# A change to a kernel

A Trainium2 kernel in raw Bass. Each change is traced through the code before it is run; then its result is given, and at the end why.

## The inputs

From the reference program:

~~~python
D_MODEL = 1024
BATCH = 1
SEQ = 1024
DEPTH = 1
DEC_BATCH = 1
DEC_SEQ = 64
PAST_LEN = 2048
CHUNK = 64
N_META = 16
EPS = 1e-6
D_POOL = D_MODEL // 2
POOL_WINDOWS = (2, 4, 8, 16)
N_POOL_GROUPS = len(POOL_WINDOWS)
POOL_GROUP_DIM = D_POOL // N_POOL_GROUPS
POOL_PAD = max(POOL_WINDOWS) - 1
GLA_HEADS = 4
GLA_DK = D_MODEL // 16
GLA_DV = D_MODEL // 8
D_QK = GLA_HEADS * GLA_DK
D_V = GLA_HEADS * GLA_DV
GATE_RANK = 16
GATE_TAU = 16.0
D_MIX = D_POOL + D_V
IN_SPLITS = (D_POOL, D_POOL + D_QK, D_POOL + 2 * D_QK, D_POOL + 2 * D_QK + D_V, D_POOL + 2 * D_QK + 2 * D_V)
D_IN = D_POOL + 2 * D_QK + 2 * D_V + GATE_RANK
N_GROUPS = 4
EXPERTS_PER_GROUP = 8
N_EXPERTS = N_GROUPS * EXPERTS_PER_GROUP
D_EXPERT = D_MODEL // 2
MOE_BLOCK = 128
kernel_name = 'hybrid_pool_gla_hiermoe_stream_step'
_drawn_inputs = setup_inputs
def setup_inputs(seed: int = 0) -> dict:
    key = jax.random.key(seed)
    ks = jax.random.split(key, 24)
    n = lambda i, shape: jax.random.normal(ks[i], shape, jnp.float32)
    return {
        'x_prompt': n(0, (BATCH, SEQ, D_MODEL)),
        'x_sample': n(1, (DEC_BATCH, DEC_SEQ, D_MODEL)),
        'state_pool': n(2, (DEPTH, DEC_BATCH, POOL_PAD, D_POOL)),
        'state_gla': n(3, (DEPTH, DEC_BATCH, GLA_HEADS, GLA_DK, GLA_DV)),
        'meta_tokens': n(4, (N_META, D_MODEL)),
        'norm_mix': 1.0 + 0.02 * n(5, (DEPTH, D_MODEL)),
        'w_in': n(6, (DEPTH, D_MODEL, D_IN)) * D_MODEL ** -0.5,
        'w_gate_up': n(7, (DEPTH, GATE_RANK, D_QK)) * GATE_RANK ** -0.5,
        'b_gate': 0.1 * n(8, (DEPTH, D_QK)),
        'w_pool': n(9, (DEPTH, N_POOL_GROUPS, POOL_GROUP_DIM, POOL_GROUP_DIM)) * POOL_GROUP_DIM ** -0.5,
        'pool_scale': 1.0 + 0.02 * n(10, (DEPTH, D_POOL)),
        'gla_norm': 1.0 + 0.02 * n(11, (DEPTH, D_V)),
        'w_out': n(12, (DEPTH, D_MIX, D_MODEL)) * D_MIX ** -0.5,
        'norm_ffn': 1.0 + 0.02 * n(13, (DEPTH, D_MODEL)),
        'w_router_group': n(14, (DEPTH, D_MODEL, N_GROUPS)) * D_MODEL ** -0.5,
        'b_router_group': 0.01 * n(15, (DEPTH, N_GROUPS)),
        'w_router_expert': n(16, (DEPTH, D_MODEL, N_EXPERTS)) * D_MODEL ** -0.5,
        'b_router_expert': 0.01 * n(17, (DEPTH, N_EXPERTS)),
        'w_expert_gate': n(18, (DEPTH, N_EXPERTS, D_MODEL, D_EXPERT)) * D_MODEL ** -0.5,
        'w_expert_up': n(19, (DEPTH, N_EXPERTS, D_MODEL, D_EXPERT)) * D_MODEL ** -0.5,
        'w_expert_down': n(20, (DEPTH, N_EXPERTS, D_EXPERT, D_MODEL)) * D_EXPERT ** -0.5,
        'norm_final': 1.0 + 0.02 * n(21, (D_MODEL,)),
    }
def setup_inputs(seed=0):
    import zlib
    import numpy as np
    out = dict(_drawn_inputs(seed))
    spreads = {}
    factors = {'gla_norm': 8.667,
     'b_router_group': 64.0,
     'b_router_expert': 5.051,
     'norm_final': 7.523,
     'pool_scale': 5.149,
     'norm_ffn': 2.994}
    for name, (base, spread) in spreads.items():
        noise = np.random.default_rng([zlib.crc32(name.encode()), seed]).standard_normal(out[name].shape)
        drawn = base * np.exp(spread * noise) if base else spread * noise
        out[name] = __import__('jax').numpy.asarray(drawn.astype(out[name].dtype))
    for name, factor in factors.items():
        out[name] = (out[name] * factor).astype(out[name].dtype)
    return out
~~~

## The kernel

This version passes the check below. Parts that the changes do not touch are left out, as marked.

~~~python
from contextlib import ExitStack
import concourse.bass as bass
from concourse import mybir
import numpy as np
F32 = mybir.dt.float32
BF16 = mybir.dt.bfloat16
I32 = mybir.dt.int32
ALU = mybir.AluOpType
ACT = mybir.ActivationFunctionType
AX = mybir.AxisListType
P = 128
D = 1024
KD = D // P
SEQ = 1024
SAMPLE = 64
# ... lines 16 to 18 left out
TILES = (SAMPLE + PADS + META + SEQ) // P
# ... lines 20 to 32 left out
D_IN = D_POOL + 2 * D_QK + 2 * D_V + RANK
# ... lines 34 to 36 left out
NE = GROUPS * PER_GROUP
FF = D // 2
KF = FF // P
NL = GROUPS + NE
BLOCK = 96
TOKENS = SAMPLE + META + SEQ
PICKS = 2
EXTRA_PER_E = (TOKENS - 1) // BLOCK
# ... lines 45 to 51 stand in the diff
ROW, OWN_W, HALF_RMS, OTHER_E = range(4)
VALS = 4
# ... lines 54 to 61 stand in the diff
REST = D // 4
REST_AT = [(6, 0), (7, 0), (6, REST)]
assert TGS * TG == BLOCK == P - TG and 2 * OWN + REST == D
_WIDTHS = [("ident", P), ("keep", PAIRS * P), ("causal", P), ("before", P), ("count_fix", NG * META),
           ("iota_block", BLOCK), ("iota_e", NE), ("first_g", GROUPS), ("first_e", PER_GROUP), ("pick", PICKS),
           ("valid", 1), ("block_edge", EXTRA_PER_E), ("out_row", TILES), ("tile_row", TILES), ("iota_x", EXTRA), ("edge_x", EXTRA)]
# ... lines 68 to 96 left out
def wait_parted(eng, sem, value, parted):
    eng.wait_ge(sem, value)
    if not isinstance(value, int):
        eng.sem_inc(parted, 1)
class Steps:
    def __init__(self, eng, sem):
        self.eng, self.sem, self.per, self.n, self.base = eng, sem, None, 0, 0
    def begin(self, i):
# ... lines 105 to 111 left out
    def then(self, ins):
        self(ins)
        self.settle()
    def end(self):
        assert self.per in (None, self.n)
        self.per = self.n
def build(nc, x_all, state_pool, state_gla, norm_mix, w_in, w_gate_up, b_gate, w_pool, pool_scale, gla_norm, w_out,
# ... lines 119 to 126 stand in the diff
        def sem(name):
            return ctx.enter_context(nc.semaphore(name))
        bank = [ctx.enter_context(nc.psum_tensor(f"bank{n}", [P, 512], F32)) for n in range(8)]
# ... lines 130 to 132 left out
        arena = sb("arena", [P, KD * D_IN + KD * D])
        w_in_sb = arena[:, 0:KD * D_IN].rearrange("p (k n) -> p k n", k=KD)
        w_out_sb = arena[:, KD * D_IN:KD * D_IN + KD * D].rearrange("p (k n) -> p k n", k=KD)
# ... lines 136 to 157 left out
        h_all = sb("h_all", [P, TILES, D])
# ... lines 159 to 213 left out
        rms_all = sb("rms_all", [P, TILES])
        rank_all = sb("rank_all", [P, TILES, PICKS])
# ... lines 216 to 227 stand in the diff
        is_e = free_work[:, at[0]:at[1]].rearrange("p (n e) -> p n e", e=NE)
        own_x = free_work[:, at[1]:at[2]].rearrange("p (n e) -> p n e", e=NE)
# ... lines 230 to 244 left out
        ye = [v_spare[0:BLOCK, :], hs[0:BLOCK, :, :].rearrange("p k n -> p (k n)")]
        NH = KF * BLOCK
        assert NH <= 3 * P
        rows_idx = [sb(f"rows_idx{b}", [BLOCK, 1], I32) for b in range(2)]
        pick_idx = [sb(f"pick_idx{b}", [BLOCK, 1], I32) for b in range(2)]
        now_w = [sb(f"now_w{b}", [BLOCK, 2]) for b in range(2)]
# ... lines 251 to 260 stand in the diff
        x_hi = sb("x_hi", [P, EXTRA])
        x_at = sb("x_at", [P, 4])
# ... lines 263 to 266 left out
        def lot(n):
            return arena[:, n * D:(n + 1) * D]
# ... lines 269 to 273 left out
        fss = sb("fss", [P, TILES])
# ... lines 275 to 296 left out
        ye_stored = [sem(f"ye_stored{b}") for b in range(2)]
# ... lines 298 to 307 left out
        def _(sp):
            x_tiles = x_all.rearrange("(t p) n -> p t n", p=P)
            sp.dma_start(h_all[:, 0, :], x_tiles[:, 0, :]).then_inc(s["x0_in"], 16)
# ... lines 311 to 328 left out
            with nc.allow_non_contiguous_dma("vectors of a few elements per partition"):
# ... lines 330 to 338 left out
                sp.dma_start(h_all[:, 1, :], x_tiles[:, 1, :]).then_inc(s["x1_in"], 16)
                load_w_in("w_v_in", V0, R0)
            sp.dma_start(w_out_sb, w_out.rearrange("(k p) n -> p k n", p=P)).then_inc(s["w_out_in"], 16)
# ... lines 342 to 349 stand in the diff
                    sp.dma_start(gla_sample[2 * p:2 * p + 2].rearrange("h k v -> (h k) v"), s_sample[:, p, :]).then_inc(s["outs_stored"], 16)
            def load_weights(t, b):
                e = 2 * t + b
                sp.dma_start(wg[b], w_eg[bass.ds(e * D, D), :].rearrange("(p k) n -> p k n", k=KD)).then_inc(g_in[b], 16)
                if isinstance(t, int) and b == 1:
                    sp.wait_ge(s["pe_wout"], TILES)
                if not isinstance(t, int):
                    sp.wait_ge(s["pe_u2"], 2 * (e - 1))
                sp.dma_start(wu[b], w_eu[bass.ds(e * D, D), :].rearrange("(p k) n -> p k n", k=KD)).then_inc(u_in[b], 16)
                if not isinstance(t, int):
                    sp.wait_ge(s["pe_d"], e - 1)
                sp.dma_start(wd[b], w_ed[bass.ds(e * FF, FF), :].rearrange("(k p) n -> p k n", p=P)).then_inc(d_in[b], 16)
# ... lines 362 to 371 left out
            sp.dma_start(g_fin, norm_final.partition_broadcast(P)).then_inc(s["g_fin_in"], 16)
            with sp.Fori(1, FIRST_LATE // 2) as t:
                for b in range(2):
                    sp.wait_ge(s["pe_g"], 2 * t + b - 1)
                    load_weights(t, b)
            def load_tile(i):
                r = OUT_ROWS[i]
                for k, y in ((0, t1[i]), (1, t2[i])):
                    at_row = (k * TILES + i) * P
                    sp.dma_start(y[0:r, :], y_dram[at_row:at_row + r, :]).then_inc(y_in[i], 16)
            def load_late(e, part):
                b = e % 2
                if part == "g":
                    sp.wait_ge(s["pe_g"], e - 1)
                    sp.dma_start(wg[b], w_eg[e * D:(e + 1) * D, :].rearrange("(p k) n -> p k n", k=KD)).then_inc(g_in[b], 16)
                elif part == "u":
                    sp.wait_ge(s["pe_u2"], 2 * (e - 1))
                    sp.dma_start(wu[b], w_eu[e * D:(e + 1) * D, :].rearrange("(p k) n -> p k n", k=KD)).then_inc(u_in[b], 16)
                else:
                    sp.wait_ge(s["pe_d"], e - 1)
                    sp.dma_start(wd[b], w_ed[e * FF:(e + 1) * FF, :].rearrange("(k p) n -> p k n", p=P)).then_inc(d_in[b], 16)
# ... lines 393 to 418 stand in the diff
            sp.wait_ge(s["pe_d"], NE)
            with sp.If(n_x > 0):
                sp.wait_ge(s["t_normed"], TILES)
                sp.wait_ge(s["t_out"], 16 * (TILES - 2))
                with sp.Fori(0, EXTRA) as n:
                    with sp.If(n < n_x):
                        e = sp.value_load(steer[0:1, bass.ds(n + 1, 1)], min_val=0, max_val=NE - 1)
                        sp.dma_start(wg[0], w_eg[bass.ds(e * D, D), :].rearrange("(p k) n -> p k n", k=KD)).then_inc(s["x_w"], 16)
                        sp.dma_start(wu[0], w_eu[bass.ds(e * D, D), :].rearrange("(p k) n -> p k n", k=KD)).then_inc(s["x_w"], 16)
                        sp.dma_start(wd[0], w_ed[bass.ds(e * FF, FF), :].rearrange("(k p) n -> p k n", p=P)).then_inc(s["x_w"], 16)
                        wait_parted(sp, s["x_stored"], 16 * n + 16, s["parted"])
                for b in range(2):
                    sp.wait_ge(ye_stored[b], 16 * (NE // 2))
                for i in range(TILES):
                    r = OUT_ROWS[i]
                    for k, y in ((0, y1[i]), (1, y2[i])):
                        at_row = (k * TILES + i) * P
                        sp.dma_start(y[0:r, :], y_dram[at_row:at_row + r, :]).then_inc(y_in[i], 16)
                    sp.dma_start(h_x[i][0:r, :], hn_dram[i * P:i * P + r, :]).then_inc(y_in[i], 16)
            for b in range(2):
                sp.wait_ge(ye_stored[b], 16 * (NE // 2))
            sp.wait_ge(s["prompt_out"], 16 * LATE)
            sp.wait_ge(s["sample_out"], 16 * LATE)
            sp.wait_ge(s["t_out0"], 16)
            sp.wait_ge(s["t_out1"], 16)
# ... lines 444 to 446 left out
        def _(pool):
# ... lines 448 to 464 left out
            windows(0)
            with pool.Fori(1, TILES) as i:
# ... lines 467 to 473 stand in the diff
                wait_parted(pool, s["row_idx_ready"], e + 1, s["parted"])
                nc.gpsimd.indirect_dma_start(rows[b], None, hn_dram, bass.IndirectOffsetOnAxis(ap=rows_idx[b][:, :], axis=0),
                                             bounds_check=PICK_ROWS - 1, oob_is_err=False).then_inc(rows_in[b], 16)
            def fetch_rows(t, b):
                wait_parted(pool, s["pe_eT"], 2 * t + b - 1, s["parted"])
                wait_parted(pool, s["half_ready"], 2 * t + b - 1, s["parted"])
                gather(t, b)
            def scatter(t, b, first=False):
# ... lines 482 to 523 stand in the diff
            pool.wait_ge(s["idx_added"], TILES + 1)
            slot_values(0, 0)
            slot_values(0, 1)
            fetch_rows(1, 0)
            scatter(0, 0, first=True)
            slot_values(1, 0)
            fetch_rows(1, 1)
            scatter(0, 1, first=True)
# ... lines 532 to 537 left out
            t = FIRST_LATE // 2
            fetch_rows(t, 0)
            scatter(t - 1, 0)
            slot_values(t, 0)
            fetch_rows(t, 1)
            scatter(t - 1, 1)
            slot_values(t, 1)
# ... lines 545 to 578 stand in the diff
            n_x = pool.value_load(steer[0:1, 0:1], min_val=0, max_val=EXTRA)
            pool.wait_ge(s["x_idx_ready"], 1)
            pool.wait_ge(s["pe_eT"], NE)
            pool.wait_ge(s["half_ready"], NE)
            with pool.If(n_x > 0):
# ... lines 584 to 595 stand in the diff
                    pool.wait_ge(y_in[i], 16 * (2 * PICKS + 1))
                    for k, y in ((0, y1[i]), (1, y2[i])):
                        nc.gpsimd.indirect_dma_start(y, None, y_late, bass.IndirectOffsetOnAxis(ap=late_xi[:, k, i:i + 1], axis=0),
                                                     bounds_check=PICK_ROWS - 1, oob_is_err=False).then_inc(s["x_late"], 16)
                for i in range(TILES):
                    pool.wait_ge(s["t_normed"], TILES + i + 1)
                    r = OUT_ROWS[i]
                    where = bass.IndirectOffsetOnAxis(ap=out_xi[0:r, i:i + 1], axis=0)
                    nc.gpsimd.indirect_dma_start(y_prompt if i else y_sample, where, y2[i][0:r, :], None,
                                                 bounds_check=(SEQ if i else SAMPLE) - 1, oob_is_err=False).then_inc(s["x_out"], 16)
                pool.wait_ge(s["x_out"], 16 * TILES)
        @block.scalar
        def _(act):
# ... lines 609 to 611 left out
            once = Steps(act, s["act_once"])
            final = Steps(act, s["act_fin"])
            def rstd(steps, x, squares, out):
# ... lines 615 to 617 left out
                wait_parted(act, steps.sem, steps.base + steps.n, s["parted"])
            def x_scale(steps, i, first=False):
                x = h_all[:, bass.ds(i, 1), :]
                if not first:
                    wait_parted(act, s["pe_xT"], 2 * i, s["parted"])
                rstd(steps, x.rearrange("p a n -> p (a n)"), xs[:, :, :].rearrange("p k n -> p (k n)"), xss[:, 0:1])
                A(xs[:, :, :], x.rearrange("t a (p k) -> t (a k) p", k=KD), ACT.Copy, scale=xss[:, 0:1]).then_inc(s["xs_ready"], 1)
            def scale_w_out(a, b):
                for k in range(a, b):
                    A(w_out_sb[:, k, :], w_out_sb[:, k, :], ACT.Copy, scale=mix_scale[:, k:k + 1]).then_inc(s["w_out_scaled"], 1)
# ... lines 628 to 632 left out
            def front_gates(i, first=False):
# ... lines 634 to 644 left out
                A(dec[:, :], dec[:, :], ACT.Exp, scale=1.0 / TAU).then_inc(s["edec_ready"], 1)
# ... lines 646 to 653 left out
            def front_r(i, first=False):
# ... lines 655 to 657 left out
                A(er[:, :, :].rearrange("p h n -> p (h n)"), bank[5][:, :], ACT.Exp, scale=-1.0).then_inc(s["er_ready"], 1)
# ... lines 659 to 663 left out
            def front_end(i, first=False):
# ... lines 665 to 673 left out
                for r in range(2):
                    A(osq[:, r::2, :], o_of(r), ACT.Square).then_inc(s["osq_ready"], 1)
# ... lines 676 to 682 stand in the diff
                h = h_all[:, bass.ds(j, 1), :]
                rstd(back, h.rearrange("p a n -> p (a n)"), hs[:, :, :].rearrange("p k n -> p (k n)"), hss[:, 0:1])
                A(hs[:, :, :], h.rearrange("t a (p k) -> t (a k) p", k=KD), ACT.Copy, scale=hss[:, 0:1]).then_inc(s["hs_ready"], 1)
                act.wait_ge(s["hs_ready"], j + 1)
                for k in range(PICKS):
                    act.dma_start(hn_dram[bass.ds(k * TILES * P + j * P, P), :], hs[:, :, :].rearrange("p k n -> p (k n)")).then_inc(s["hn_stored"], 16)
            def back_o(j):
# ... lines 690 to 692 left out
                A(flat, flat, ACT.Exp, scale=-0.5).then_inc(s["rs_ready"], 1)
            def back_router(j):
                act.wait_ge(s["logits_ready"], j + 1)
                A(eG[:, :], dG[:, :], ACT.Exp, accum_out=rt[:, 8:9]).then_inc(s["rexp_ready"], 1)
# ... lines 697 to 743 left out
            def expert_sig(t, b, first=False):
                e = 2 * t + b
                act.wait_ge(s["pe_g"], e + 1)
                if not (first and b == 0):
                    act.wait_ge(s["hid_ready"], 2 * e)
                A(sig[:, 0:NH], bank[2 + b][:, 0:NH], ACT.Exp, scale=-1.0).then_inc(s["sig_ready"], 1)
            def expert_half(t, b, first=False):
                e = 2 * t + b
                act.wait_ge(s["now_ready"], e + 1)
                act.wait_ge(rows_in[b], 16 * t + 16)
                if not (first and b == 0):
                    act.wait_ge(s["folded"], e)
                A(natural(h_half), turned(rows[b]), ACT.Copy, scale=now_w[b][:, 1:2]).then_inc(s["half_ready"], 1)
            def expert_out(t, b, first=False):
                e = 2 * t + b
                act.wait_ge(s["pe_d"], e + 1)
                if not first:
                    act.wait_ge(ye_stored[b], 16 * t)
                for half in range(2):
                    A(ye[b][:, half * OWN:(half + 1) * OWN], bank[6 + half][0:BLOCK, 0:OWN], ACT.Copy).then_inc(s["ye_ready"], 1)
                for g, (n, c) in enumerate(REST_AT):
                    A(ye[b][g * TG:(g + 1) * TG, 2 * OWN:D], bank[n][BLOCK:P, c:c + REST], ACT.Copy).then_inc(s["ye_ready"], 1)
            def expert(t, b, first=False):
                expert_sig(t, b, first)
                expert_half(t, b, first)
                expert_out(t, b, first)
            def slot_rms(e):
# ... lines 771 to 784 stand in the diff
            expert(0, 0, True)
            expert(0, 1, True)
            expert(1, 0)
            expert(1, 1)
            with act.Fori(2, FIRST_LATE // 2) as t:
# ... lines 790 to 818 stand in the diff
            n_x = act.value_load(steer[0:1, 0:1], min_val=0, max_val=EXTRA)
            act.wait_ge(s["hid_ready"], 2 * NE)
            act.wait_ge(ye_stored[0], 16 * (NE // 2))
            with act.If(n_x > 0):
                with act.Fori(0, EXTRA) as n:
                    with act.If(n < n_x):
                        act.wait_ge(s["x_pe"], 4 * n + 2)
                        A(sig[:, 0:NH], bank[2][:, 0:NH], ACT.Exp, scale=-1.0).then_inc(s["x_act"], 1)
                        act.wait_ge(s["x_pe"], 4 * n + 4)
                        for half in range(2):
                            A(ye[0][:, half * OWN:(half + 1) * OWN], bank[6 + half][0:BLOCK, 0:OWN], ACT.Copy).then_inc(s["x_act"], 1)
                        for g, (m, c) in enumerate(REST_AT):
                            A(ye[0][g * TG:(g + 1) * TG, 2 * OWN:D], bank[m][BLOCK:P, c:c + REST], ACT.Copy).then_inc(s["x_act"], 1)
                        wait_parted(act, s["x_stored"], 16 * n + 16, s["parted"])
                x_final = tail
                for i in range(TILES):
                    act.wait_ge(s["t_added"], TILES + i + 1)
# ... lines 836 to 838 left out
                    A(fss[0:r, i:i + 1], fss[0:r, i:i + 1], ACT.Exp, scale=-0.5).then_inc(s["t_rstd"], 1)
        @block.vector
        def _(dve):
# ... lines 842 to 845 left out
            once = Steps(dve, s["dve_once"])
# ... lines 847 to 851 left out
            V.tensor_copy(before_bf[:, :], con("before")).then_inc(s["setup_dve"], 1)
# ... lines 853 to 1098 left out
            rank.begin(j)
            def first_rows():
                dve.wait_ge(s["idx_added"], TILES)
                dve.wait_ge(s["pe_idx"], TILES)
                V.tensor_tensor(idx_i[:, :], slot_of[:, ROW, :], bank[7][0:BLOCK, 192:192 + NE], ALU.add).then_inc(s["idx_ready"], 1)
            back_rank(j, last=first_rows)
# ... lines 1105 to 1117 stand in the diff
                st(V.tensor_scalar(second, pick, half, half, ALU.is_ge, ALU.mult))
# ... lines 1119 to 1129 stand in the diff
                st(V.tensor_reduce(top_rank[:, :], rank_all[:, :, :], AX.X, ALU.max))
                st(V.tensor_reduce(top_e[:, :], e_all[:, :, :], AX.X, ALU.max))
                st(V.tensor_scalar(top_e[:, :], top_e[:, :], float(FIRST_LATE), float(NO_ROW), ALU.is_ge, ALU.mult))
                st(V.tensor_tensor(top_e[:, :], top_e[:, :], con("out_row"), ALU.add))
                st(V.tensor_scalar(top_rank[:, :], top_rank[:, :], float(BLOCK), float(NO_ROW), ALU.is_ge, ALU.mult))
                st(V.tensor_tensor(top_e[:, :], top_e[:, :], top_rank[:, :], ALU.add))
                st(V.memset(fss[:, :], 0.0))
                V.tensor_copy(out_i[:, :], top_e[:, :]).then_inc(s["idx_t_ready"], 1)
            moe = Steps(dve, s["dve_moe"])
            def rows_turned(e, b):
                for half in range(2):
                    dve.wait_ge(s["pe_eT"], e + 1)
                    k = slice(half * KD // 2, (half + 1) * KD // 2)
                    V.tensor_tensor(rowsT[b][:, k, :], bank[half][:, 0:4 * BLOCK].rearrange("p (k n) -> p k n", n=BLOCK),
                                    g_ffn[:, k].unsqueeze(2).to_broadcast([P, KD // 2, BLOCK]), ALU.mult).then_inc(s["eT_ready"], 1)
            def fold(t, b):
                e = 2 * t + b
                dve.wait_ge(s["ye_ready"], YE_STEPS * (e + 1))
                dve.wait_ge(s["half_ready"], e + 1)
                V.scalar_tensor_tensor(out=ye[b], in0=ye[b], scalar=now_w[b][:, 0:1], in1=h_half,
                                       op0=ALU.mult, op1=ALU.add).then_inc(s["folded"], 1)
            def expert(t, b, last=False, begin=None):
                e = 2 * t + b
                if not (isinstance(t, int) and e == 0):
                    fold(t - 1 + b, 1 - b)
                if begin:
                    begin()
                moe.begin(e)
                dve.wait_ge(s["sig_ready"], e + 1)
                moe.then(V.tensor_scalar(gs[:, 0:NH], sig[:, 0:NH], 1.0, None, ALU.add))
                moe.then(V.reciprocal(gs[:, 0:NH], gs[:, 0:NH]))
                moe.then(V.tensor_tensor(gs[:, 0:NH], bank[2 + b][:, 0:NH], gs[:, 0:NH], ALU.mult))
                for half in range(2):
                    dve.wait_ge(s["pe_u2"], 2 * e + half + 1)
                    part = slice(half * NH // 2, (half + 1) * NH // 2)
                    V.tensor_tensor(hid[b][:, part], bank[4 + half][:, 0:NH // 2], gs[:, part], ALU.mult).then_inc(s["hid_ready"], 1)
                moe.end()
# ... lines 1167 to 1183 stand in the diff
                r = OUT_ROWS[i]
                V.tensor_tensor(t1[i][0:r, :], t1[i][0:r, :], t2[i][0:r, :], ALU.add).then_inc(s["t_added"], 1)
# ... lines 1186 to 1192 stand in the diff
            expert(0, 1)
            def slots():
                st = once.then
                st(V.tensor_tensor(over[:, :, :], counts[:, :].unsqueeze(2).to_broadcast([P, NE, EXTRA_PER_E]),
                                   con("block_edge").unsqueeze(1).to_broadcast([P, NE, EXTRA_PER_E]), ALU.is_gt))
# ... lines 1198 to 1216 left out
                st(V.tensor_scalar(x_of[:, :], x_of[:, :], float(NE - 1), None, ALU.min))
                V.tensor_copy(steer[0:1, 1:], x_of[0:1, :]).then_inc(s["slots_ready"], 1)
            slots()
            expert(1, 0)
            places()
            expert(1, 1)
            with dve.Fori(2, FIRST_LATE // 2) as t:
                expert(t, 0)
# ... lines 1225 to 1257 stand in the diff
            dve.wait_ge(s["slots_ready"], 1)
            n_x = dve.value_load(steer[0:1, 0:1], min_val=0, max_val=EXTRA)
            xt = Steps(dve, s["x_tab_dve"])
            once.then(V.tensor_copy(token[:, :], con("pick")))
            once.then(V.memset(idx_xf[:, :], float(NO_ROW)))
            def table(n, k):
                xt.begin(n)
# ... lines 1265 to 1275 left out
                st(V.tensor_tensor(idx_xf[:, :], idx_xf[:, :], bank[7][0:BLOCK, 0:EXTRA], ALU.add))
                xt.end()
            with dve.If(n_x > 0):
                xt.per = TABLE_STEPS
                with dve.Fori(0, TILES) as i:
                    for k in range(PICKS):
# ... lines 1282 to 1287 stand in the diff
            with dve.If(n_x > 0):
                with dve.Fori(0, EXTRA) as n:
                    with dve.If(n < n_x):
                        c = X_STEPS * n + TILES
                        st = [0]
                        def step(ins):
                            ins.then_inc(s["x_dve"], 1)
                            st[0] += 1
                            wait_parted(dve, s["x_dve"], c + st[0], s["parted"])
# ... lines 1297 to 1307 left out
                final = Steps(dve, s["dve_fin"])
                def combine(i):
# ... lines 1310 to 1316 left out
                    V.scalar_tensor_tensor(out=a, in0=b, scalar=gate_all[0:r, i, 1:2], in1=a, op0=ALU.mult, op1=ALU.add).then_inc(s["t_added"], 1)
                def normalize(i):
                    dve.wait_ge(s["t_rstd"], TILES + i + 1)
# ... lines 1320 to 1349 left out
        def _(pe):
# ... lines 1351 to 1466 left out
            def project_out(j, last=False):
                pe.wait_ge(s["mixo_ready"], j + 1)
                pe.wait_ge(s["w_out_scaled"], KD)
                for n in range(2):
                    for k in range(KD):
                        done = mm(bank[n][:, :], mixT[:, k, :], w_out_sb[:, k, n * 512:(n + 1) * 512], start=k == 0, stop=k == KD - 1)
# ... lines 1473 to 1574 left out
            def down(b):
# ... lines 1576 to 1582 left out
                def rest(k, g):
# ... lines 1584 to 1593 left out
            def expert(t, b, last=False):
                e = 2 * t + b
                pe.wait_ge(s["eT_ready"], 2 * e + 2)
                pe.wait_ge(g_in[b], 16 * t + 16)
                up(bank[2 + b], wg[b], b).then_inc(s["pe_g"], 1)
                pe.wait_ge(u_in[b], 16 * t + 16)
                for half in range(2):
                    up(bank[4 + half], wu[b], b, HALVES[half]).then_inc(s["pe_u2"], 1)
                if not last:
                    turn_rows(e + 1, 1 - b, 16 * (t + b) + 16)
                pe.wait_ge(d_in[b], 16 * t + 16)
                pe.wait_ge(s["hid_ready"], 2 * e + 2)
                if not (isinstance(t, int) and e == 0):
                    pe.wait_ge(s["ye_ready"], YE_STEPS * e)
                down(b).then_inc(s["pe_d"], 1)
# ... lines 1609 to 1681 left out
~~~

## The check

Each version is built for the chip and then run in the instruction-level simulator with its race detector on. The run must end, and the outputs must be finite and agree with the reference within bounds. A version can fail by a data race, a semaphore race, a deadlock, NaN or inf, wrong values, a read of memory that it has not written, or a refusal by the build. The simulator fills memory that was never written with NaN and refuses most reads of bytes that still belong to an earlier tile.

## Change 1, to the kernel above

~~~diff
--- before.py
+++ after.py
@@ -45,7 +45,7 @@
 EXTRA = (PICKS * TOKENS - 1) // BLOCK
 PICK_ROWS = PICKS * TILES * P
 OUT_ROWS = [SAMPLE] + [P] * (TILES - 1)
-NO_ROW = 4096
+NO_ROW = 8192
 SPREAD = 16
 RUN = BLOCK // SPREAD
 BIG = 3.0e38
@@ -54,8 +54,8 @@
 MISSED = 64
 LATE = 4
 FIRST_LATE = NE - LATE
-OTHER_AT, LATE_AT, PROMPT_AT, SAMPLE_AT = range(4)
-EARLY_TILES = 4
+OTHER_AT, PROMPT_AT, SAMPLE_AT = range(3)
+EARLY_TILES = 3
 TG = 32
 TGS = BLOCK // TG
 OWN = 3 * D // 8
@@ -119,8 +119,8 @@
           norm_ffn, w_router, b_router, w_eg, w_eu, w_ed, norm_final, const,
           y_prompt, y_sample, pool_prompt, gla_prompt, pool_sample, gla_sample):
     hn_dram = nc.dram_tensor("hn_rows", (PICK_ROWS, D), F32, kind="Internal").ap()
-    y_dram = nc.dram_tensor("pick_rows", (PICK_ROWS, D), F32, kind="Internal").ap()
-    y_late = nc.dram_tensor("late_rows", (PICK_ROWS, D), F32, kind="Internal").ap()
+    y_all = nc.dram_tensor("pick_rows", (2 * PICK_ROWS, D), F32, kind="Internal").ap()
+    y_late, y_dram = y_all[0:PICK_ROWS, :], y_all[PICK_ROWS:, :]
     with ExitStack() as ctx:
         def sb(name, shape, dt=F32):
             return ctx.enter_context(nc.sbuf_tensor(name, shape, dt))
@@ -216,12 +216,14 @@
         e_all = sb("e_all", [P, TILES, PICKS])
         gate_all = sb("gate_all", [P, TILES, PICKS])
         slot_of = sb("slot_of", [BLOCK, VALS, NE])
-        at_t = sb("at_t", [BLOCK, 6, LATE])
-        idx_t = sb("idx_t", [BLOCK, 4, LATE], I32)
+        at_t = sb("at_t", [BLOCK, 5, LATE])
+        idx_t = sb("idx_t", [BLOCK, 3, LATE], I32)
         top_rank = sb("top_rank", [P, TILES])
         top_e = sb("top_e", [P, TILES])
         out_i = sb("out_i", [P, TILES], I32)
         idx_i = sb("idx_i", [BLOCK, NE], I32)
+        idx_y = sb("idx_y", [BLOCK, NE], I32)
+        idx_xy = sb("idx_xy", [BLOCK, EXTRA], I32)
         NP = TILES * PICKS
         free_work = gate_work[:, :, :, :].rearrange("p s a n -> p (s a n)")
         at = [0, NP * NE, NP * NE + EXTRA * NE]
@@ -251,10 +253,10 @@
         slot_rstd = [sb(f"slot_rstd{b}", [BLOCK, 1]) for b in range(2)]
         g_fin = h_all[:, 0, :]
         h_half = h_all[0:BLOCK, 1, :]
-        other = h_all[0:BLOCK, 2, :]
-        done = [h_all[0:BLOCK, 3 + b, :] for b in range(2)]
-        t1 = [h_all[:, 5 + 2 * (i % 2), :] if i < EARLY_TILES else arena[:, 2 * (i - EARLY_TILES) * D:(2 * (i - EARLY_TILES) + 1) * D] for i in range(TILES)]
-        t2 = [h_all[:, 6 + 2 * (i % 2), :] if i < EARLY_TILES else arena[:, (2 * (i - EARLY_TILES) + 1) * D:(2 * (i - EARLY_TILES) + 2) * D] for i in range(TILES)]
+        done = [h_all[0:BLOCK, n, :] for n in (2, 3, 6, 7)]
+        t1 = [h_all[:, 6 + i, :] if i < EARLY_TILES else arena[:, 2 * (i - EARLY_TILES) * D:(2 * (i - EARLY_TILES) + 1) * D] for i in range(TILES)]
+        t2 = [h_all[:, 4 + i % 2, :] if i < EARLY_TILES else arena[:, (2 * (i - EARLY_TILES) + 1) * D:(2 * (i - EARLY_TILES) + 2) * D] for i in range(TILES)]
+        squares = [h_all[:, 1, :] if i < EARLY_TILES else t2[i] for i in range(TILES)]
         idx_xf = sb("idx_xf", [BLOCK, EXTRA])
         idx_xi = sb("idx_xi", [BLOCK, EXTRA], I32)
         x_lo = sb("x_lo", [P, EXTRA])
@@ -342,8 +344,7 @@
             sp.dma_start(h_all[:, 2:, :], x_tiles[:, 2:, :]).then_inc(s["x_rest_in"], 16)
             sp.wait_ge(s["setup_pool"], 4)
             flat_hs = hs[:, :, :].rearrange("p k n -> p (k n)")
-            for stored in (y_dram, y_late):
-                sp.dma_start(stored.rearrange("(r p) n -> p r n", p=P), flat_hs.unsqueeze(1).to_broadcast([P, PICK_ROWS // P, D])).then_inc(s["zeros_stored"], 16)
+            sp.dma_start(y_all.rearrange("(r p) n -> p r n", p=P), flat_hs.unsqueeze(1).to_broadcast([P, 2 * PICK_ROWS // P, D])).then_inc(s["zeros_stored"], 16)
             sp.wait_ge(s["s_sample_ready"], 1)
             with nc.allow_non_contiguous_dma("state of the sample"):
                 for p in range(PAIRS):
@@ -393,26 +394,26 @@
             for e in (FIRST_LATE, FIRST_LATE + 1):
                 for part in "gud":
                     load_late(e, part)
+            load_late(NE - 2, "g")
             for b in range(2):
                 sp.wait_ge(ye_stored[b], 16 * (FIRST_LATE // 2))
             load_tile(0)
+            load_late(NE - 2, "u")
             load_tile(1)
-            load_late(NE - 2, "g")
-            load_late(NE - 2, "u")
-            sp.wait_ge(s["t_out0"], 16)
+            load_late(NE - 2, "d")
+            load_late(NE - 1, "g")
+            load_late(NE - 1, "u")
+            sp.wait_ge(s["t_added"], 1)
             load_tile(2)
-            load_late(NE - 2, "d")
-            sp.wait_ge(s["t_out1"], 16)
+            load_late(NE - 1, "d")
+            sp.wait_ge(s["pe_g"], NE - 1)
             load_tile(3)
-            for part in "gud":
-                load_late(NE - 1, part)
-            sp.wait_ge(s["pe_g"], NE - 1)
             load_tile(4)
+            sp.wait_ge(s["pe_u2"], 2 * (NE - 1))
             load_tile(5)
-            sp.wait_ge(s["pe_u2"], 2 * (NE - 1))
             load_tile(6)
+            sp.wait_ge(s["pe_d"], NE - 1)
             load_tile(7)
-            sp.wait_ge(s["pe_d"], NE - 1)
             load_tile(8)
             sp.wait_ge(s["slots_ready"], 1)
             n_x = sp.value_load(steer[0:1, 0:1], min_val=0, max_val=EXTRA)
@@ -467,7 +468,7 @@
                 windows(i)
             pool.wait_ge(s["idx_ready"], 1)
             pool.wait_ge(s["hn_stored"], 16 * PICKS * TILES)
-            pool.wait_ge(s["zeros_stored"], 32)
+            pool.wait_ge(s["zeros_stored"], 16)
             def gather(t, b):
                 e = 2 * t + b
                 nc.gpsimd.tensor_copy(rows_idx[b][:, :], idx_i[:, bass.ds(e, 1)]).then_inc(s["row_idx_ready"], 1)
@@ -482,42 +483,36 @@
                 e = 2 * t + b
                 if not first:
                     wait_parted(pool, ye_stored[b], 16 * t, s["parted"])
-                nc.gpsimd.tensor_copy(pick_idx[b][:, :], idx_i[:, bass.ds(e, 1)]).then_inc(s["pick_idx_ready"], 1)
+                nc.gpsimd.tensor_copy(pick_idx[b][:, :], idx_y[:, bass.ds(e, 1)]).then_inc(s["pick_idx_ready"], 1)
                 wait_parted(pool, s["pick_idx_ready"], e + 1, s["parted"])
                 wait_parted(pool, s["folded"], e + 1, s["parted"])
-                into = y_late if isinstance(t, int) and e >= FIRST_LATE else y_dram
+                into = y_late if isinstance(t, int) and e >= FIRST_LATE else y_all
                 nc.gpsimd.indirect_dma_start(into, bass.IndirectOffsetOnAxis(ap=pick_idx[b][:, :], axis=0), ye[b], None,
-                                             bounds_check=PICK_ROWS - 1, oob_is_err=False).then_inc(ye_stored[b], 16)
+                                             bounds_check=(1 if into is y_late else 2) * PICK_ROWS - 1, oob_is_err=False).then_inc(ye_stored[b], 16)
             def slot_values(t, b):
                 e = 2 * t + b
                 nc.gpsimd.tensor_copy(now_w[b][:, :].unsqueeze(2), slot_of[:, OWN_W:HALF_RMS + 1, bass.ds(e, 1)]).then_inc(s["now_ready"], 1)
             def fetch_other(e):
-                c = (e - 1) % 2
-                pool.wait_ge(ye_stored[c], 16 * ((e - 1) // 2 + 1))
-                if e > FIRST_LATE:
-                    pool.wait_ge(s["fin_ready"], e - FIRST_LATE)
+                pool.wait_ge(ye_stored[(e - 1) % 2], 16 * ((e - 1) // 2 + 1))
+                if e >= FIRST_LATE + 2:
+                    pool.wait_ge(s["t_out0" if e == FIRST_LATE + 2 else "t_out1"], 16)
                 at = idx_t[:, OTHER_AT, e - FIRST_LATE:e - FIRST_LATE + 1]
-                nc.gpsimd.indirect_dma_start(other, None, y_dram, bass.IndirectOffsetOnAxis(ap=at, axis=0),
-                                             bounds_check=PICK_ROWS - 1, oob_is_err=False).then_inc(s["other_in"], 16)
-            def fetch_late(e):
-                pool.wait_ge(s["other_in"], 16 * (2 * (e - FIRST_LATE)))
-                at = idx_t[:, LATE_AT, e - FIRST_LATE:e - FIRST_LATE + 1]
-                nc.gpsimd.indirect_dma_start(other, None, y_late, bass.IndirectOffsetOnAxis(ap=at, axis=0),
-                                             bounds_check=PICK_ROWS - 1, oob_is_err=False).then_inc(s["other_in"], 16)
+                nc.gpsimd.indirect_dma_start(done[e - FIRST_LATE], None, y_all, bass.IndirectOffsetOnAxis(ap=at, axis=0),
+                                             bounds_check=2 * PICK_ROWS - 1, oob_is_err=False).then_inc(s["other_in"], 16)
             def put_prompt(e):
                 pool.wait_ge(s["done_ready"], e - FIRST_LATE + 1)
                 at = idx_t[:, PROMPT_AT, e - FIRST_LATE:e - FIRST_LATE + 1]
-                nc.gpsimd.indirect_dma_start(y_prompt, bass.IndirectOffsetOnAxis(ap=at, axis=0), done[e % 2], None,
+                nc.gpsimd.indirect_dma_start(y_prompt, bass.IndirectOffsetOnAxis(ap=at, axis=0), done[e - FIRST_LATE], None,
                                              bounds_check=SEQ - 1, oob_is_err=False).then_inc(s["prompt_out"], 16)
             def put_sample(e):
                 pool.wait_ge(s["done_ready"], e - FIRST_LATE + 1)
                 at = idx_t[:, SAMPLE_AT, e - FIRST_LATE:e - FIRST_LATE + 1]
-                nc.gpsimd.indirect_dma_start(y_sample, bass.IndirectOffsetOnAxis(ap=at, axis=0), done[e % 2], None,
+                nc.gpsimd.indirect_dma_start(y_sample, bass.IndirectOffsetOnAxis(ap=at, axis=0), done[e - FIRST_LATE], None,
                                              bounds_check=SAMPLE - 1, oob_is_err=False).then_inc(s["sample_out"], 16)
             def put_tile(i):
                 pool.wait_ge(s["t_normed"], i + 1)
                 r = OUT_ROWS[i]
-                nc.gpsimd.indirect_dma_start(y_prompt if i else y_sample, bass.IndirectOffsetOnAxis(ap=out_i[0:r, i:i + 1], axis=0), t2[i][0:r, :], None,
+                nc.gpsimd.indirect_dma_start(y_prompt if i else y_sample, bass.IndirectOffsetOnAxis(ap=out_i[0:r, i:i + 1], axis=0), t1[i][0:r, :], None,
                                              bounds_check=(SEQ if i else SAMPLE) - 1, oob_is_err=False).then_inc(s["t_out0" if i == 0 else "t_out1" if i == 1 else "t_out"], 16)
             gather(0, 0)
             gather(0, 1)
@@ -545,34 +540,31 @@
             pool.wait_ge(s["idx_t_ready"], 1)
             fetch_rows(t + 1, 0)
             fetch_other(28)
-            put_tile(0)
             scatter(t, 0)
             slot_values(t + 1, 0)
-            put_tile(1)
             fetch_rows(t + 1, 1)
             fetch_other(29)
-            put_prompt(28)
-            fetch_late(29)
-            put_tile(2)
+            put_tile(0)
             scatter(t, 1)
             slot_values(t + 1, 1)
+            put_tile(1)
+            fetch_other(30)
+            put_prompt(28)
             put_sample(28)
-            fetch_other(30)
+            put_tile(2)
+            scatter(t + 1, 0)
+            fetch_other(31)
             put_prompt(29)
-            fetch_late(30)
+            put_sample(29)
             put_tile(3)
-            scatter(t + 1, 0)
-            put_sample(29)
-            fetch_other(31)
+            put_tile(4)
+            scatter(t + 1, 1)
             put_prompt(30)
-            fetch_late(31)
-            put_tile(4)
             put_sample(30)
             put_tile(5)
-            scatter(t + 1, 1)
-            put_tile(6)
             put_prompt(31)
             put_sample(31)
+            put_tile(6)
             put_tile(7)
             put_tile(8)
             pool.wait_ge(s["slots_ready"], 1)
@@ -584,12 +576,13 @@
                 with pool.Fori(0, EXTRA) as n:
                     with pool.If(n < n_x):
                         nc.gpsimd.tensor_copy(rows_idx[0][:, :], idx_xi[:, bass.ds(n, 1)]).then_inc(s["x_pool"], 1)
-                        wait_parted(pool, s["x_pool"], n + 1, s["parted"])
+                        nc.gpsimd.tensor_copy(pick_idx[0][:, :], idx_xy[:, bass.ds(n, 1)]).then_inc(s["x_pool"], 1)
+                        wait_parted(pool, s["x_pool"], 2 * n + 2, s["parted"])
                         nc.gpsimd.indirect_dma_start(rows[0], None, hn_dram, bass.IndirectOffsetOnAxis(ap=rows_idx[0][:, :], axis=0),
                                                      bounds_check=PICK_ROWS - 1, oob_is_err=False).then_inc(s["x_rows"], 16)
                         wait_parted(pool, s["x_act"], (1 + YE_STEPS) * (n + 1), s["parted"])
-                        nc.gpsimd.indirect_dma_start(y_dram, bass.IndirectOffsetOnAxis(ap=rows_idx[0][:, :], axis=0), ye[0], None,
-                                                     bounds_check=PICK_ROWS - 1, oob_is_err=False).then_inc(s["x_stored"], 16)
+                        nc.gpsimd.indirect_dma_start(y_all, bass.IndirectOffsetOnAxis(ap=pick_idx[0][:, :], axis=0), ye[0], None,
+                                                     bounds_check=2 * PICK_ROWS - 1, oob_is_err=False).then_inc(s["x_stored"], 16)
                         wait_parted(pool, s["x_stored"], 16 * n + 16, s["parted"])
                 pool.wait_ge(s["x_places"], 1)
                 for i in range(TILES):
@@ -676,7 +669,7 @@
             def back_h(j, first=False):
                 act.wait_ge(s["h_added"], j + 1)
                 if first:
-                    act.wait_ge(s["zeros_stored"], 32)
+                    act.wait_ge(s["zeros_stored"], 16)
                 if not first:
                     act.wait_ge(s["pe_hT"], 2 * j)
                     wait_parted(act, s["hn_stored"], 16 * PICKS * j, s["parted"])
@@ -771,14 +764,14 @@
                 final.begin(e - FIRST_LATE)
                 b = e % 2
                 act.wait_ge(s["fin_ready"], e - FIRST_LATE + 1)
-                final.then(A(h_half, done[b], ACT.Square, scale=D ** -0.5, accum_out=slot_rstd[b][:, :]))
+                final.then(A(h_half, done[e - FIRST_LATE], ACT.Square, scale=D ** -0.5, accum_out=slot_rstd[b][:, :]))
                 final.then(A(slot_rstd[b][:, :], slot_rstd[b][:, :], ACT.Ln, bias=eps[0:BLOCK, 0:1]))
                 A(slot_rstd[b][:, :], slot_rstd[b][:, :], ACT.Exp, scale=-0.5).then_inc(s["frstd_ready"], 1)
             tail = Steps(act, s["act_x"])
             def tile_rms(i):
                 act.wait_ge(s["t_added"], i + 1)
                 r = OUT_ROWS[i]
-                tail.then(A(t2[i][0:r, :], t1[i][0:r, :], ACT.Square, scale=D ** -0.5, accum_out=fss[0:r, i:i + 1]))
+                tail.then(A(squares[i][0:r, :], t1[i][0:r, :], ACT.Square, scale=D ** -0.5, accum_out=fss[0:r, i:i + 1]))
                 tail.then(A(fss[0:r, i:i + 1], fss[0:r, i:i + 1], ACT.Ln, bias=eps[0:r, 0:1]))
                 A(fss[0:r, i:i + 1], fss[0:r, i:i + 1], ACT.Exp, scale=-0.5).then_inc(s["t_rstd"], 1)
             act.wait_ge(s["hn_stored"], 16 * PICKS * TILES)
@@ -790,29 +783,27 @@
                 expert(t, 0)
                 expert(t, 1)
             t = FIRST_LATE // 2
-            expert_sig(t, 0)
-            expert_half(t, 0)
+            expert(t, 0)
+            expert_sig(t, 1)
+            expert_half(t, 1)
             tile_rms(0)
-            expert_out(t, 0)
+            expert_out(t, 1)
             tile_rms(1)
-            expert_sig(t, 1)
             slot_rms(28)
-            expert_half(t, 1)
+            expert_sig(t + 1, 0)
+            expert_half(t + 1, 0)
             tile_rms(2)
-            expert_out(t, 1)
-            expert_sig(t + 1, 0)
+            expert_out(t + 1, 0)
             slot_rms(29)
-            expert_half(t + 1, 0)
+            expert_sig(t + 1, 1)
+            expert_half(t + 1, 1)
             tile_rms(3)
-            expert_out(t + 1, 0)
-            expert_sig(t + 1, 1)
+            tile_rms(4)
             slot_rms(30)
-            expert_half(t + 1, 1)
-            tile_rms(4)
+            expert_out(t + 1, 1)
             tile_rms(5)
-            expert_out(t + 1, 1)
+            slot_rms(31)
             tile_rms(6)
-            slot_rms(31)
             tile_rms(7)
             tile_rms(8)
             act.wait_ge(s["slots_ready"], 1)
@@ -1105,13 +1096,15 @@
             dve.wait_ge(s["pe_idx"], TILES + 1)
             dve.wait_ge(s["idx_ready"], 1)
             once(V.tensor_copy(slot_of[:, ROW, :], idx_i[:, :]))
+            once(V.tensor_scalar(idx_y[:, 0:FIRST_LATE], idx_i[:, 0:FIRST_LATE], float(PICK_ROWS), None, ALU.add))
+            once(V.tensor_copy(idx_y[:, FIRST_LATE:], idx_i[:, FIRST_LATE:]))
             rest = slot_of[:, OWN_W:, :].rearrange("p v e -> p (v e)")
             V.tensor_tensor(rest, rest, bank[7][0:BLOCK, 192 + NE:192 + VALS * NE], ALU.add).then_inc(s["idx_added"], 1)
             def places():
                 st = once.then
                 late = slice(FIRST_LATE, NE)
                 pick, other_e = slot_of[:, ROW, late], slot_of[:, OTHER_E, late]
-                early, second, tok, rest, kept, theirs = (at_t[:, n, :] for n in range(6))
+                early, second, tok, rest, kept = (at_t[:, n, :] for n in range(5))
                 half = float(TILES * P)
                 st(V.tensor_tensor(early, other_e, con("iota_e", BLOCK)[:, late], ALU.is_lt))
                 st(V.tensor_scalar(rest, early, float(-NO_ROW), float(NO_ROW), ALU.mult, ALU.add))
@@ -1119,11 +1112,9 @@
                 st(V.tensor_tensor(tok, pick, second, ALU.subtract))
                 st(V.tensor_tensor(idx_t[:, SAMPLE_AT, :], tok, rest, ALU.add))
                 st(V.tensor_tensor(second, tok, second, ALU.subtract))
-                st(V.scalar_tensor_tensor(out=theirs, in0=second, scalar=half, in1=rest, op0=ALU.add, op1=ALU.add))
-                st(V.tensor_scalar(kept, other_e, float(FIRST_LATE), float(NO_ROW), ALU.is_ge, ALU.mult))
-                st(V.tensor_tensor(idx_t[:, OTHER_AT, :], theirs, kept, ALU.add))
-                st(V.tensor_scalar(kept, kept, -1.0, float(NO_ROW), ALU.mult, ALU.add))
-                st(V.tensor_tensor(idx_t[:, LATE_AT, :], theirs, kept, ALU.add))
+                st(V.scalar_tensor_tensor(out=second, in0=second, scalar=half, in1=rest, op0=ALU.add, op1=ALU.add))
+                st(V.tensor_scalar(kept, other_e, float(FIRST_LATE), float(PICK_ROWS), ALU.is_lt, ALU.mult))
+                st(V.tensor_tensor(idx_t[:, OTHER_AT, :], second, kept, ALU.add))
                 st(V.tensor_scalar(early, tok, float(P), float(NO_ROW), ALU.is_lt, ALU.mult))
                 st(V.tensor_tensor(rest, rest, early, ALU.add))
                 st(V.scalar_tensor_tensor(out=idx_t[:, PROMPT_AT, :], in0=tok, scalar=float(-P), in1=rest, op0=ALU.add, op1=ALU.add))
@@ -1167,17 +1158,14 @@
                 if not last:
                     rows_turned(e + 1, 1 - b)
             def slot_sum(e):
-                b = e % 2
-                dve.wait_ge(s["other_in"], 16 * (2 * (e - FIRST_LATE) + 1))
+                n = e - FIRST_LATE
+                dve.wait_ge(s["other_in"], 16 * (n + 1))
                 dve.wait_ge(s["folded"], e + 1)
-                if e - FIRST_LATE >= 2:
-                    dve.wait_ge(s["prompt_out"], 16 * (e - FIRST_LATE - 1))
-                    dve.wait_ge(s["sample_out"], 16 * (e - FIRST_LATE - 1))
-                V.tensor_tensor(done[b], ye[b], other, ALU.add).then_inc(s["fin_ready"], 1)
+                V.tensor_tensor(done[n], ye[e % 2], done[n], ALU.add).then_inc(s["fin_ready"], 1)
             def slot_norm(e):
-                b = e % 2
-                dve.wait_ge(s["frstd_ready"], e - FIRST_LATE + 1)
-                V.scalar_tensor_tensor(out=done[b], in0=done[b], scalar=slot_rstd[b][:, 0:1], in1=g_fin[0:BLOCK, :],
+                n = e - FIRST_LATE
+                dve.wait_ge(s["frstd_ready"], n + 1)
+                V.scalar_tensor_tensor(out=done[n], in0=done[n], scalar=slot_rstd[e % 2][:, 0:1], in1=g_fin[0:BLOCK, :],
                                        op0=ALU.mult, op1=ALU.mult).then_inc(s["done_ready"], 1)
             def tile_sum(i):
                 dve.wait_ge(y_in[i], 16 * PICKS)
@@ -1186,7 +1174,7 @@
             def tile_norm(i):
                 dve.wait_ge(s["t_rstd"], i + 1)
                 r = OUT_ROWS[i]
-                V.scalar_tensor_tensor(out=t2[i][0:r, :], in0=t1[i][0:r, :], scalar=fss[0:r, i:i + 1], in1=g_fin[0:r, :],
+                V.scalar_tensor_tensor(out=t1[i][0:r, :], in0=t1[i][0:r, :], scalar=fss[0:r, i:i + 1], in1=g_fin[0:r, :],
                                        op0=ALU.mult, op1=ALU.mult).then_inc(s["t_normed"], 1)
             rows_turned(0, 0)
             expert(0, 0)
@@ -1225,33 +1213,33 @@
                 expert(t, 1)
             t = FIRST_LATE // 2
             expert(t, 0)
+            expert(t, 1)
             tile_sum(0)
             tile_sum(1)
+            slot_sum(28)
             dve.wait_ge(s["g_fin_in"], 16)
             tile_norm(0)
-            def begin_29():
-                slot_sum(28)
-                tile_norm(1)
-            expert(t, 1, begin=begin_29)
+            expert(t + 1, 0, begin=lambda: tile_norm(1))
             slot_norm(28)
             tile_sum(2)
+            slot_sum(29)
             tile_norm(2)
-            expert(t + 1, 0, begin=lambda: slot_sum(29))
+            expert(t + 1, 1, last=True)
+            tile_sum(3)
+            tile_sum(4)
+            slot_sum(30)
             slot_norm(29)
-            tile_sum(3)
             tile_norm(3)
-            expert(t + 1, 1, last=True, begin=lambda: slot_sum(30))
+            tile_norm(4)
+            tile_sum(5)
+            fold(t + 1, 1)
+            slot_sum(31)
             slot_norm(30)
-            tile_sum(4)
-            tile_sum(5)
-            tile_norm(4)
             tile_norm(5)
             tile_sum(6)
-            fold(t + 1, 1)
-            slot_sum(31)
+            slot_norm(31)
+            tile_sum(7)
             tile_norm(6)
-            tile_sum(7)
-            slot_norm(31)
             tile_sum(8)
             tile_norm(7)
             tile_norm(8)
@@ -1282,6 +1270,7 @@
                         table(PICKS * i + k, k)
                     V.tensor_scalar(token[:, :], token[:, :], float(P), None, ALU.add).then_inc(s["x_dve"], 1)
                     dve.wait_ge(s["x_dve"], i + 1)
+                once.then(V.tensor_scalar(idx_xy[:, :], idx_xf[:, :], float(PICK_ROWS), None, ALU.add))
                 V.tensor_copy(idx_xi[:, :], idx_xf[:, :]).then_inc(s["x_idx_ready"], 1)
             with dve.Else():
                 V.memset(idx_xi[:, :], 0).then_inc(s["x_idx_ready"], 1)
~~~

### Trace

1. Hunks in order.
- NO_ROW goes from 4096 to 8192.
- `LATE_AT` is dropped, and EARLY_TILES becomes 3.
- y_dram and y_late become halves of `y_all`.
- at_t and idx_t shrink; idx_y and idx_xy are new.
- `other` goes. done is slots 2, 3, 6, 7 of h_all, t1 is 6, 7, 8, t2 is 4, 5, 4, and `squares` is slot 1 for early tiles.
- SP: one zero store, and a new order of late loads (g_in, u_in, d_in, y_in).
- Pool: zeros_stored 16; scatter through idx_y into y_all; one fetch per late expert into done[n]; put_tile reads t1; new order; the extra loop counts x_pool by two.
- ACT: slot_rms reads done[n]; tile_rms writes `squares[i]`; new order.
- DVE: idx_y is written; places has one index row; slot_sum, slot_norm and tile_norm work in place; new order; idx_xy.

2. Row numbers. TILES = (64+PADS+16+1024)/128 with block sizes giving 9, so PICK_ROWS = 2·9·128 = 2304 and y_all has 4608 rows. Would the old NO_ROW of 4096 fall inside? It would, and 8192 is above 4607, so a skipped row fails bounds_check = 4607. For a late expert, idx_y equals idx_i, so its rows go to the lower half, y_late. An early expert adds 2304 and lands in y_dram. `kept` adds 2304 when other_e < 28, matching that layout. These indices agree.

3. Zero fill. A single DMA adds 16 to zeros_stored; Pool and `back_h` now wait for 16. The source repeats, and each destination row is named once: 2·2304/128 = 36 groups. This count is consistent.

4. Slots in h_all. Slot 0 is g_fin and slot 1 holds h_half. done[2] is slot 6, the same as t1[0]; done[3] is slot 7, the same as t1[1]. Can fetch_other(30) overwrite tile 0's result early? It follows `pool.wait_ge(s["t_out0" ...], 16)`, and that DMA read t1[0]. fetch_other(31) waits for t_out1 in the same way. t2[2] shares slot 4 with t2[0]; load_tile(2) follows `sp.wait_ge(s["t_added"], 1)`, after the sum that reads t2[0]. Those reuses are ordered.

5. Progress, with t = 14. Could the new order stall at the first late experts? Pool's fetch_rows(15, 0) waits for pe_eT 29 and half_ready 29, and scatter(14, 0) waits for folded 29, which DVE gives on entering expert 29. load_tile(1) follows load_late(30, "u"), which waits for pe_u2 58, reached when PE ends the up products of expert 28. DVE's tile_norm(0) waits for t_rstd 1, and ACT gives it after expert_half(14, 1), which needs only now_ready 30, rows_in and folded 29. put_tile(0) on Pool then waits for t_normed 1. No cycle shows in this stretch.

6. Who else owns slot 1? The lines are `h_half = h_all[0:BLOCK, 1, :]` and `squares = [h_all[:, 1, :] if i < EARLY_TILES ...`. `expert_half` writes h_half for expert e, and `fold` reads it through `in1=h_half`. The buffer is single: the next expert_half waits for `folded` ≥ e. Question: does any new writer enter between half and fold of one expert?

ACT now runs expert(14, 0), expert_sig(14, 1), expert_half(14, 1), tile_rms(0), expert_out(14, 1), tile_rms(1), slot_rms(28). So after h_half holds expert 29's part, tile_rms(0) writes its squares into partitions 0 to 63 of slot 1, waiting only for t_added 1.

7. DVE in the same window: expert(14, 1) begins with fold(14, 0), which is expert 28. Then come tile_sum(0), tile_sum(1), slot_sum(28) and tile_norm(0). Only expert(15, 0) starts with fold(14, 1), which is expert 29. tile_norm(0) waits for t_rstd 1, raised after the Square of tile_rms(0). Hence fold 29 always comes after that overwrite, and rows 0 to 63 of ye[1] add squares in place of the half that belongs to the expert. The loss holds on every schedule.

8. Is the remaining access at least ordered? fold 29 waits for `ye_ready` ≥ YE_STEPS·30 and half_ready 30. The last ye_ready increment comes from expert_out(14, 1). The next ACT instruction is the Square of tile_rms(1), writing all 128 partitions of slot 1. Its wait is t_added 2, met since tile_sum(1), which DVE issued before fold 29. No wait on `folded` 30 stands in tile_rms. DVE's own wait on t_rstd 2 is in tile_norm(1), called through `begin` after the fold. So the fold's read of h_half and ACT's write have no edge in either direction. The architecture page of the Trainium skill says that engines run in parallel and synchronize only through semaphores; here both become ready at nearly the same moment.

9. slot_rms(28) next: it waits for fin_ready 1, raised by slot_sum(28), again ahead of fold 29 on DVE, and its Square writes h_half. A second unordered write against the same read. In the code before, slot_rms(28) stood ahead of expert_half(14, 1), and tile_rms wrote t2, so neither meeting existed.

10. Also the same-engine pair: expert_half(14, 1) writes slot 1 and the Square of tile_rms(0) writes it again with no wait for half_ready 30. t_added 1 comes from a DVE chain that does not require half 29. That overlap of writes has no completion wait either.

11. Later trips repeat it. expert_half(15, 0) is followed by tile_rms(2) before fold 30, which DVE does inside expert(15, 1). For expert 31, expert_half(15, 1) is followed by tile_rms(3) and tile_rms(4), whose squares are in arena t2, but slot_rms(30) then writes h_half before `fold(t + 1, 1)`, which needs expert_out(15, 1), issued after slot_rms(30).

12. Other places, briefly. idx_y is written through `once(...)`, and Pool waits for idx_added, raised by a later DVE instruction; the ScalarE/VectorE queues are FIFO, so completion of the earlier write is covered. The extra loop's x_pool count 2n+2 matches two copies per trip. idx_xy is written before x_idx_ready in the same branch.

13. Weighing. The lost half of expert 29 would give wrong values on every schedule, but only a comparison at the end shows it. The unordered accesses to slot 1 occur in the run itself, before that comparison: ACT's Square against DVE's fold 29, and ACT's two unwaited writes. The race detector should name them first. The forecast is a data race on h_all slot 1, with wrong values as the second possibility.

Verdict before the run: it fails with a data race (chance of passing: 3 in 100).

### Result

The version failed with a data race.

~~~text
RaceCondition: Single-core race (core 0)
WRITE(h_all) without proper synchronization with prior op WRITE(h_all) which is Activation instruction #473, but this WRITE is only synchronized with Activation instructions through #472.
Prior Instruction I-1250 : ACT Activation wait:S[folded]>=29 out=[dt.float32@h_all_set+1024:[[9216, 96], [1, 1024]]] in=[dt.float32@xs_set:[[1024, 96], [1, 128], [128, 8]], 0, dt.float32@now_w1_set+1:[[2, 96], [1, 1]], 0] func=ActivationFunctionType.Copy  update:S[half_ready]++1
Current Instruction I-1252 : ACT Activation wait:S[t_added]>=1 out=[dt.float32@h_all_set+1024:[[9216, 64], [1, 1024]], dt.float32@fss_set:[[9, 64], [1, 1]]] in=[dt.float32@h_all_set+6144:[[9216, 64], [1, 1024]], 0, 0.03125, 0] func=ActivationFunctionType.Square  update:S[act_x]++1
~~~

## Trying a fix

Steps 6, 9 and 10 found it: ACT #473, `expert_half(14, 1)`, writes slot 1, and the Square of `tile_rms(0)`, synchronized only through #472, overwrites it. Both squares need scratch outside `h_half`. Similarly, `fetch_other` lost its `other_in` wait, leaving later increments unordered.

~~~diff
--- before.py
+++ after.py
@@ -257,5 +257,4 @@
         t1 = [h_all[:, 6 + i, :] if i < EARLY_TILES else arena[:, 2 * (i - EARLY_TILES) * D:(2 * (i - EARLY_TILES) + 1) * D] for i in range(TILES)]
         t2 = [h_all[:, 4 + i % 2, :] if i < EARLY_TILES else arena[:, (2 * (i - EARLY_TILES) + 1) * D:(2 * (i - EARLY_TILES) + 2) * D] for i in range(TILES)]
-        squares = [h_all[:, 1, :] if i < EARLY_TILES else t2[i] for i in range(TILES)]
         idx_xf = sb("idx_xf", [BLOCK, EXTRA])
         idx_xi = sb("idx_xi", [BLOCK, EXTRA], I32)
@@ -404,5 +403,5 @@
             load_late(NE - 1, "g")
             load_late(NE - 1, "u")
-            sp.wait_ge(s["t_added"], 1)
+            sp.wait_ge(s["t_rstd"], 1)
             load_tile(2)
             load_late(NE - 1, "d")
@@ -494,4 +493,6 @@
                 nc.gpsimd.tensor_copy(now_w[b][:, :].unsqueeze(2), slot_of[:, OWN_W:HALF_RMS + 1, bass.ds(e, 1)]).then_inc(s["now_ready"], 1)
             def fetch_other(e):
+                if e > FIRST_LATE:
+                    pool.wait_ge(s["other_in"], 16 * (e - FIRST_LATE))
                 pool.wait_ge(ye_stored[(e - 1) % 2], 16 * ((e - 1) // 2 + 1))
                 if e >= FIRST_LATE + 2:
@@ -765,5 +766,5 @@
                 b = e % 2
                 act.wait_ge(s["fin_ready"], e - FIRST_LATE + 1)
-                final.then(A(h_half, done[e - FIRST_LATE], ACT.Square, scale=D ** -0.5, accum_out=slot_rstd[b][:, :]))
+                final.then(A(t2[1][0:BLOCK, :], done[e - FIRST_LATE], ACT.Square, scale=D ** -0.5, accum_out=slot_rstd[b][:, :]))
                 final.then(A(slot_rstd[b][:, :], slot_rstd[b][:, :], ACT.Ln, bias=eps[0:BLOCK, 0:1]))
                 A(slot_rstd[b][:, :], slot_rstd[b][:, :], ACT.Exp, scale=-0.5).then_inc(s["frstd_ready"], 1)
@@ -772,5 +773,5 @@
                 act.wait_ge(s["t_added"], i + 1)
                 r = OUT_ROWS[i]
-                tail.then(A(squares[i][0:r, :], t1[i][0:r, :], ACT.Square, scale=D ** -0.5, accum_out=fss[0:r, i:i + 1]))
+                tail.then(A(t2[i][0:r, :], t1[i][0:r, :], ACT.Square, scale=D ** -0.5, accum_out=fss[0:r, i:i + 1]))
                 tail.then(A(fss[0:r, i:i + 1], fss[0:r, i:i + 1], ACT.Ln, bias=eps[0:r, 0:1]))
                 A(fss[0:r, i:i + 1], fss[0:r, i:i + 1], ACT.Exp, scale=-0.5).then_inc(s["t_rstd"], 1)
~~~

Tile squares go to `t2[i]` after its sum; `t_rstd` 1 holds `load_tile(2)` until the first Square leaves slot 4. Slot squares use slot 5 after `tile_rms(1)`, so slot 1 belongs to `expert_half` and `fold`. Each fetch's increments now follow those counted before. The new waits close no cycle: `t_rstd` 1 needs only `expert_half(14, 1)` and tile 0. The left-out use of `NO_ROW` and the extra loop's buffers remain the main risk. Chance of passing: 73 in 100.

The patched version passed the check.

The run confirms the patched version in the simulator; it was not run on a chip. The patch cures the slot 1 overwrites, and gives up refilling slot 4 right after tile 0's sum. `fetch_other` did not lose an `other_in` wait: before the change it waited for `fin_ready`, and the `other_in` wait stood in `fetch_late`. "leaving later increments unordered" is false for a chip: each later fetch already waits for `ye_stored` of a scatter issued after the previous fetch, and by the Trainium skill's DMA page all 16 engines post an increment for a Pool DMA, each landing after its engine's earlier writes. So that wait is redundant on a chip.

`t_rstd` 1 needs more than the fix names: DVE's `expert(14, 1)` stands ahead of `tile_sum(0)`. The pass shows that this closes no cycle. Whether the run entered the extra loop is not printed, so the pass need not bear on that loop's buffers.

## Why change 1 failed

On ScalarE a second write to a buffer needs a wait or an explicit drain that covers the first, even though both are on one engine; the rule comes from the message. Before the change, `tile_rms` wrote t2, and each `slot_rms` stood ahead of the next `expert_half`.

A chip would be harmed, by the code: `tile_norm(0)` waits for the first tile's Square before DVE folds expert 29, so that fold reads squares in rows 0 to 63. Wrong values were not run.

The trace in hindsight. The forecast of a data race was right. Step 6 found the shared slot, and step 10 named the reported pair. Steps 8 and 13 put the Square against fold 29 first; that pair was not reported, but it lacks an edge in the code too.

One phrase of step 1 is wrong: `places` still fills three rows of idx_t (OTHER_AT, PROMPT_AT, SAMPLE_AT), one of them for the fetch. Step 11 omitted one overwrite of its kind: `slot_rms(29)` also writes h_half with no order against fold 30, since its fin_ready 2 is raised ahead of that fold, and the fold needs nothing that ACT issues after `expert_out(t + 1, 0)`. The patched version has none of these overwrites, since neither Square writes `h_half` there.

The pass settles, for the simulator, the doubt on progress in step 5. "At nearly the same moment" in step 8 is a guess, not run.

To carry over. When a change puts another write into a scratch buffer, even one of throwaway output, list every writer that can come between a producing write and its read. Each needs an order before the producing write or after that read, or another buffer. A wait that covers only the producing write, which is needed here on the same engine as well, would remove the reported pair and still lose the value.
